# A change to a kernel

A Trainium2 kernel in Tile. Each change is traced through the code before it is run; then its result is given, and at the end why.

## The inputs

From the reference program:

~~~python
D_MODEL = 1024
BATCH = 1
SEQ = 256
DEPTH = 2
GRID_W = 64
CTX_LEN = 256
RW_HEADS = 6
RW_HEAD_DIM = 64
RW_WIDTH = 384
RW_DECAY_LORA = 64
RW_AAA_LORA = 64
RW_GATE_LORA = 128
RW_GN_EPS = 64e-5
S5_GROUPS = 16
S5_GROUP_CH = 16
S5_WIDTH = 256
S5_STATE = 64
S5_DT_MIN = 1e-3
S5_DT_MAX = 1e-1
ML_HEADS = 4
ML_HEAD_DIM = 96
ML_WIDTH = 384
ML_CHUNK = 64
ML_EPS = 1e-5
D_FF = 2816
N_BRANCH = 3
N_MOD = 9
LN_EPS = 1e-5
DEEPNORM_ALPHA = (2.0 * DEPTH) ** 0.25
DEEPNORM_BETA = (8.0 * DEPTH) ** -0.25
CONV_COLS = 3 * RW_WIDTH + 2 * ML_WIDTH
IN_SPLITS = (CONV_COLS, ML_WIDTH, ML_WIDTH, 4 * ML_HEADS, S5_WIDTH, RW_DECAY_LORA, RW_AAA_LORA, RW_GATE_LORA, N_BRANCH * D_MODEL)
IN_WIDTH = CONV_COLS + 2 * ML_WIDTH + 4 * ML_HEADS + S5_WIDTH + RW_DECAY_LORA + RW_AAA_LORA + RW_GATE_LORA + N_BRANCH * D_MODEL
kernel_name = 'hybrid_rwkv7_s5_mlstm_prefix_dit'
~~~

The reference program's inputs, by name, type and shape:

~~~text
x: float32 [1, 256, 1024]
c: float32 [1, 1024]
ctx: float32 [1, 256, 1024]
c_ctx: float32 [1024]
ada_w: float32 [2, 1024, 9216]
ada_b: float32 [2, 9216]
ln_g: float32 [2, 3, 1024]
ln_b: float32 [2, 3, 1024]
ffn_w_gate: float32 [2, 2, 1024, 2816]
ffn_w_up: float32 [2, 2, 1024, 2816]
ffn_w_down: float32 [2, 2, 2816, 1024]
w_in: float32 [2, 1024, 6288]
conv_w: float32 [2, 3, 3, 1920]
rw_w0: float32 [2, 2, 384]
rw_w_up: float32 [2, 2, 64, 384]
rw_a0: float32 [2, 2, 384]
rw_a_up: float32 [2, 2, 64, 384]
rw_g_up: float32 [2, 128, 384]
rw_k_k: float32 [2, 384]
rw_k_a: float32 [2, 384]
rw_r_k: float32 [2, 6, 64]
rw_gn_g: float32 [2, 384]
rw_gn_b: float32 [2, 384]
s5_a_re: float32 [2, 2, 16, 64]
s5_a_im: float32 [2, 2, 16, 64]
s5_log_dt: float32 [2, 2, 16]
s5_b_re: float32 [2, 2, 16, 64, 16]
s5_b_im: float32 [2, 2, 16, 64, 16]
s5_c_re: float32 [2, 2, 16, 16, 64]
s5_c_im: float32 [2, 2, 16, 16, 64]
s5_d: float32 [2, 256]
s5_glu_w: float32 [2, 256, 256]
s5_glu_b: float32 [2, 256]
ml_gate_b: float32 [2, 2, 2, 4]
ml_norm_g: float32 [2, 384]
up_rw: float32 [2, 384, 1024]
up_s5: float32 [2, 256, 1024]
up_ml: float32 [2, 384, 1024]
br_gate_b: float32 [2, 3072]
w_out: float32 [2, 1024, 1024]
~~~

## The kernel

This version passes the check below. Parts that the changes do not touch are left out, as marked.

~~~python
import numpy as np
import concourse.bass as bass
import concourse.tile as tile
from concourse import mybir
F32 = mybir.dt.float32
F32R = mybir.dt.float32r
AF = mybir.ActivationFunctionType
OP = mybir.AluOpType
AX = mybir.AxisListType.X
PSUM = bass.MemoryType.PSUM
DRAM = bass.MemoryType.DRAM
ALPHA = 4.0 ** 0.25
# ... lines 13 to 47 left out
def layout(i):
    i = {k: np.asarray(v) for k, v in i.items()}
# ... lines 50 to 117 left out
FILL = (
# ... lines 119 to 123 left out
class Net:
    def __init__(self, tc, I, out, dump=None):
        self.tc, self.nc, self.I, self.out = tc, tc.nc, I, out
# ... lines 127 to 139 left out
    def split(self, x, hi, lo, eng=None):
        nc = self.nc
        nc.scalar.activation(hi, x, AF.Copy)
# ... lines 143 to 174 left out
    def small(self, name="mx"):
        return self.pp.tile([128, 512], F32, name=name, tag="mx", bufs=self.pbufs[1])
    def prep(self, name):
        return self.pp.tile([128, 512], F32, name=name, tag="mp", bufs=self.pbufs[2])
    def rsqrt(self, x):
        self.nc.gpsimd.tensor_tensor(x, x, self.mhalf[:, :x.free_size()], op=OP.pow)
    def spread(self, out, col):
        c = col.to_broadcast([128, 128]) if col.free_size() == 1 else col
# ... lines 183 to 192 left out
    def load_silu_c(self, pool):
        nc = self.nc
        self.sc = pool.tile([128, 2, 1024], F32, name="sc", tag="sc", bufs=1)
        nc.scalar.dma_start(self.sc.rearrange("p v k -> p (v k)"), self.I["cv"].rearrange("v k -> (v k)").unsqueeze(0).to_broadcast([128, 2048]))
        nc.scalar.activation(self.sc, self.sc, AF.Silu)
    def ada_first(self, pool, c):
# ... lines 199 to 207 left out
        ps = self.small("ada")
# ... lines 209 to 216 left out
        def rest():
            r = pool.tile([128, 512], F32, name="adar", tag="adar", bufs=1)
            nc.vector.tensor_copy(r, ps)
            pt = self.small("adat")
# ... lines 221 to 238 left out
    def pivot(self):
        nc = self.nc
        pm = self.small("piv")
# ... lines 242 to 244 left out
    def norm_add(self, pool, py, m, v, gate):
        w = slice(256 * v, 256 * v + 256)
        self.nc.vector.scalar_tensor_tensor(self.t[:, m, w], py, gate, self.t[:, m, w], op0=OP.mult, op1=OP.add)
    def norm_sum(self, pool, m, v):
        nc = self.nc
        w = slice(256 * v, 256 * v + 256)
# ... lines 251 to 265 left out
    def norm_stats(self, pool, v):
# ... lines 267 to 269 left out
        pb = self.small("lnb")
# ... lines 271 to 284 left out
    def norm_end(self, pool, l, j, v, nxt, stats):
        nc = self.nc
        V, A = nc.vector, nc.scalar
        w = slice(256 * v, 256 * v + 256)
# ... lines 289 to 291 left out
        if nxt is None:
            for k in range(8):
                x = self.t[:, k, w]
                V.tensor_tensor(x, x, mean, op=OP.subtract)
                V.tensor_tensor(x, x, rstd, op=OP.mult)
                A.activation(x, x, AF.Identity, scale=lng[:, k:k + 1], bias=lnb[:, k:k + 1])
# ... lines 298 to 300 left out
        gs, bs = (pool.tile([128, 8], F32, name=n, tag=n, bufs=2) for n in ("gs", "bs"))
        ga = self.gap.tile([128, 16], F32, name="ga", tag="ga", bufs=2)
        nc.gpsimd.tensor_scalar(gs[:, 0:8], self.m(ln_, v, sc), 1.0, 1.0, op0=OP.add, op1=OP.mult)
        nc.gpsimd.tensor_tensor(bs[:, 0:8], gs[:, 0:8], lnb, op=OP.mult)
        nc.gpsimd.tensor_tensor(bs[:, 0:8], bs[:, 0:8], self.m(ln_, v, sh), op=OP.add)
        nc.gpsimd.tensor_tensor(gs[:, 0:8], gs[:, 0:8], lng, op=OP.mult)
        nc.gpsimd.tensor_scalar(ga[:, 0:8], lng, ALPHA, 0.0, op0=OP.mult, op1=OP.add)
        nc.gpsimd.tensor_scalar(ga[:, 8:16], lnb, self.nlb[:, 3 * l + j:3 * l + j + 1], ALPHA, op0=OP.add, op1=OP.mult)
        for k in range(8):
            x = self.t[:, k, w]
            V.tensor_tensor(x, x, mean, op=OP.subtract)
            V.tensor_tensor(x, x, rstd, op=OP.mult)
            u = pool.tile([128, 256], F32, name="lnu", tag="lnu", bufs=3)
            A.activation(u, x, AF.Identity, scale=gs[:, k:k + 1], bias=bs[:, k:k + 1])
# ... lines 315 to 330 left out
    def ffn(self, pool, l, j, vecs, gate, nxt, slots, ahead=None, rest=None):
        nc = self.nc
        tok = (256 * vecs[0], 512)
        both = len(vecs) == 2
# ... lines 335 to 337 left out
        def gate_up(f, W, r):
            a, b = r
            U = self.U(a, b)
            pg = self.dense("pg")
            self.mm3(pg[:, :b - a], W[0], U, K8)
            pu = self.dense("pu")
            self.mm3(pu[:, :b - a], W[1], U, K8)
            glu(f, r, pg, pu)
        def glu(f, r, pg, pu):
            a, b = r
            s = pool.tile([128, 512], F32, name="s", tag="tmp", bufs=3)
            nc.scalar.activation(s[:, a:b], pg[:, :b - a], AF.Silu)
            nc.vector.tensor_tensor(s[:, a:b], s[:, a:b], pu[:, :b - a], op=OP.mult)
# ... lines 351 to 354 left out
        def down(m, W, f0, f1, vs):
            a, b = 256 * vs[0], 256 * vs[-1] + 256
            py = self.dense("py")
            self.mm3(py[:, :b - a], W, lambda part, f: H[f][part][:, a:b], [(f - f0, f) for f in range(f0, f1)])
            for v in vs:
                self.norm_add(pool, py[:, 256 * v - a:256 * v - a + 256], m, v, hg[:, v, m:m + 1])
                if f1 == 22:
                    self.norm_sum(pool, m, v)
        for f0, f1 in ((0, 8), (8, 16), (16, 22)):
            f = f0
            if rest and f0 == 0:
                with self.pool("first") as ip:
                    then = self.ada_first(ip, 0)
                    W = [load(0)]
                    pp = [[self.dense(n) for n in ("pg", "pu")] for f in (0, 1)]
# ... lines 370 to 441 left out
    def s5_small(self, pool, l):
        nc, tt = self.nc, self.nc.vector.tensor_tensor
        ts = nc.vector.tensor_scalar
        T = lambda n: pool.tile([128, 16], F32, name=n, tag="s5" + n, bufs=1)
# ... lines 446 to 452 left out
        ts(lr, are, -1e-4, None, op0=OP.min)
        tt(th, aim, dt, op=OP.mult)
        tt(e, lr, dt, op=OP.mult)
# ... lines 456 to 458 left out
        tt(m4, rm, rm, op=OP.mult)
        tt(m4, m4, m4, op=OP.mult)
        ts(k, th, 1 / TWO_PI, MAGIC, op0=OP.mult, op1=OP.add)
        ts(k, k, -MAGIC, None, op0=OP.add)
# ... lines 463 to 488 left out
        ts(a, pw[:, 0, :, 1], -1.0, None, op0=OP.add)
        b = pw[:, 1, :, 1]
        tt(d, lr, lr, op=OP.mult)
        tt(e, aim, aim, op=OP.mult)
        tt(d, d, e, op=OP.add)
        nc.vector.reciprocal(d, d)
        tt(cr, a, lr, op=OP.mult)
        tt(e, b, aim, op=OP.mult)
        tt(cr, cr, e, op=OP.add)
        tt(cr, cr, d, op=OP.mult)
        tt(ci, b, lr, op=OP.mult)
        tt(e, a, aim, op=OP.mult)
        tt(ci, ci, e, op=OP.subtract)
        tt(ci, ci, d, op=OP.mult)
# ... lines 503 to 511 left out
        for q, (src, f) in enumerate(((0, 1.0), (0, -1.0), (1, -1.0))):
            ts(lc[:, q, 0], pw[:, src, 0:8, 1:5], f, None, op0=OP.mult)
            ts(lc[:, q, 1], pw[:, src, 8:16, 4:0:-1], f, None, op0=OP.mult)
        return ph[1], lb, lc, d8
    def s5_prep(self, pool, l, small, ada):
        ext = pool.tile([128, 2, 20, 32], F32, name="s5ext", tag="s5ext", bufs=1)
        self.nc.vector.memset(ext[:, :, 4:10], 0.0)
        ph, lb, lc, d8 = small
# ... lines 520 to 525 left out
        def double(t, n, m):
# ... lines 527 to 529 left out
            cn, sn = (t[:, r, :, n - 1:n].to_broadcast([128, 16, m]) for r in range(2))
# ... lines 531 to 554 left out
    def s5_pair(self, pool, l, i, ph, lb, lc, d8, ext):
        nc = self.nc
        st = {}
        T = lambda n, shape: pool.tile(shape, F32, name=n, tag=n, bufs=1)
        v2 = lambda x: x.rearrange("p (d i) k -> p d i k", d=2)[:, :, i]
        def angles():
# ... lines 561 to 566 left out
            lo = [v2(ph[0][:, r]).unsqueeze(2).to_broadcast(F) for r in range(2)]
            hi = [v2(ph[1][:, r]).unsqueeze(3).to_broadcast(F) for r in range(2)]
            for r, (x, y, op) in enumerate(((0, 1, OP.subtract), (1, 0, OP.add))):
                nc.scalar.activation(t[:, r, :, 0:16], v2(ph[0][:, r]), AF.Copy)
# ... lines 571 to 573 left out
        def tables():
            t = T("s5tab", [128, 4, 2, 128])
            z = lambda x: x.rearrange("p (s c) -> p s c", s=2)
            for q, (r, f) in enumerate(((0, 1.0), (1, -1.0), (1, 1.0), (1, -1.0))):
                nc.scalar.activation(t[:, q, 0], st["e"][:, r, 0], AF.Copy, scale=f)
                nc.scalar.activation(z(t[:, q, 1]), z(st["e"][:, r, 1])[:, :, ::-1], AF.Copy, scale=f)
# ... lines 580 to 585 left out
        w4 = lambda x: x.unsqueeze(3).to_broadcast(F)
        b4 = lambda x: x.unsqueeze(2).to_broadcast(F)
# ... lines 588 to 608 left out
        def turn():
            ps = self.small("s5s")
# ... lines 611 to 615 left out
            nc.scalar.activation(st["m"][:, 128:640], ps, AF.Copy)
        def within():
# ... lines 618 to 620 left out
            ps = self.small("s5k")
# ... lines 622 to 624 left out
            nc.scalar.activation(dg, ident[:, 96:128], AF.Copy, scale=d8[:, i:i + 1])
# ... lines 626 to 630 left out
            for s in range(4):
                for t in range(4):
                    q = 32 * (3 + s - t if t >= s else s - t)
                    nc.scalar.activation(st["m"][32 * s:32 * s + 32, 32 * t:32 * t + 32], ps[q:q + 32, 0:32] if t >= s else ps[q:q + 32, 32:64], AF.Copy)
            nc.scalar.dma_start(self.s5t[l][i][:, 0:1152], st["m"])
        return load, stack, lambda: (turn(), within()), angles, tables
    def exp_small(self, pool, out, x):
        ts, tt = self.nc.vector.tensor_scalar, self.nc.vector.tensor_tensor
# ... lines 639 to 641 left out
        ts(y, x, 88.0, -87.0, op0=OP.min, op1=OP.max)
        ts(n, y, 1.0 / LN2, MAGIC, op0=OP.mult, op1=OP.add)
        ts(n, n, -MAGIC, None, op0=OP.add)
        for c in (0.693359375, LN2 - 0.693359375):
            self.nc.vector.scalar_tensor_tensor(y, n, -c, y, op0=OP.mult, op1=OP.add)
        ts(p, y, 1.0 / 5040, 1.0 / 720, op0=OP.mult, op1=OP.add)
        for c in (1.0 / 120, 1.0 / 24, 1.0 / 6, 0.5, 1.0, 1.0):
            tt(p, p, y, op=OP.mult)
            ts(p, p, c, None, op0=OP.add)
        ts(n, n, 127.0, 8388608.0, op0=OP.add, op1=OP.mult)
        self.nc.vector.tensor_copy(i, n)
        tt(out, p, i.bitcast(F32), op=OP.mult)
    def sincos(self, e, sn, cs, x, t):
        A = self.nc.scalar
        e.tensor_scalar(x, x, PI_DN, -PI_DN, op0=OP.min, op1=OP.max)
        A.activation(sn, x, AF.Sin)
        A.activation(t, x, AF.Sin, scale=0.5)
# ... lines 659 to 678 left out
    def win(self, l, i, a=0, b=512, W=None, room=None):
        W = W or self.wtile(self.I["win"][l, i])
        ps = (room or self.dense)("pz")
        self.mm3(ps[:, :b - a], W, self.U(a, b), self.K8)
        return ps[:, :b - a]
    def win_halves(self, l, i, a, b=512):
        ps = self.dense("pz")
# ... lines 686 to 692 left out
    def mixer(self, l, pool):
        nc = self.nc
        A, G = nc.scalar, nc.gpsimd
# ... lines 696 to 720 left out
        def evac(i, ps):
            x = stage.tile([128, 512 - a0], F32, name="sg", tag="st", bufs=2)
            A.activation(x, ps, AF.Tanh, scale=0.5, bias=half[:, i:i + 1])
            A.dma_start(self.gates[i][:, a0:], x)
        rest = list(range(24))
        def products(ahead):
# ... lines 727 to 752 left out
            for g, i in enumerate(rest):
                ps = self.dense("pz")[:, :n]
# ... lines 755 to 761 left out
            for m in range(8):
                acc = self.um[:, m]
                for q in (1, 2):
                    sg = self.rp.tile([128, 256], F32, name="usg", tag="usg", bufs=2)
                    nc.sync.dma_start(sg, self.gates[8 * q + m][:, a0:])
                    pu = self.dense("pup")[:, :n]
                    yield from mm(pu, i, U, True, True)
                    i += 1
                    o = acc if q == 1 else sg
                    nc.vector.scalar_tensor_tensor(o, sg, 1.0, pu, op0=OP.add, op1=OP.mult)
                nc.vector.tensor_tensor(acc, acc, sg, op=OP.add)
        def take(i, ps, a, b):
            if i < 9:
                w = self.P("conv", 9, 9 * i)
                x = zp.tile([128, 512], F32, name="cz", tag="cz", bufs=3)
                A.activation(x[:, a:b], ps, AF.Copy)
                A.activation(z[i][:, a:b], ps, AF.Copy, scale=w[:, 4:5])
                self.conv(x, 128, w, z[i], range(a // 256, b // 256))
            elif i == 9:
                A.activation(wa[0][0:64, a:b], ps[0:64], AF.Tanh)
                A.activation(wa[1][64:128, a:b], ps[64:128], AF.Copy)
            elif i == 10:
                A.activation(gd[:, a:b], ps, AF.Tanh, scale=0.5)
                G.tensor_scalar(gd[:, a:b], gd[:, a:b], 1.0, 1.0, op0=OP.add, op1=OP.mult)
            elif i < 13:
                for q in range(4):
                    for t in range(4):
                        o = us[32 * t:32 * t + 32, 4 * (i - 11) + q, a // 4:b // 4]
                        (nc.vector.tensor_copy if t == 3 else lambda o, x: A.activation(o, x, AF.Copy))(o, ps[32 * q:32 * q + 32, t::4])
            else:
                x = stage.tile([128, 512], F32, name="st", tag="st", bufs=2)
                A.activation(x[:, a:b], ps, AF.Copy)
                A.dma_start(zml[i - 13 if i < 19 else 6][:, a:b], x[:, a:b])
        with self.pool(f"ml{l}") as mp:
            with self.pool(f"s5w{l}") as sw:
                us = sw.tile([128, 8, 128], F32, name="s5us")
                W = [self.nextw(self.I["win"][l, i]) for i in (11, 12)]
                for v in range(2):
                    for i, w in zip((11, 12), W):
                        a, b = 256 * v, 256 * v + 256
                        take(i, self.win(l, i, a, b, w, self.prep if v else None), a, b)
# ... lines 803 to 806 left out
            for y in range(2):
                tts = range(2, 4) if last and y else range(4)
                for t2 in (tts[:2], tts[2:]):
# ... lines 810 to 822 left out
                    for t in t2:
                        x = stage.tile([128, 512], F32, name="st", tag="st", bufs=2)
                        if y == 0:
                            A.activation(x[:, :384], pv[t][:, :384], AF.Copy)
                        else:
                            A.activation(x[:, :384], pv[t][:, :384], AF.Tanh, scale=0.5)
                        A.dma_start(zvo[:, y, t, :], x[:, :384])
            qk = [mp.tile([96, 512], F32, name=f"qk{i}") for i in range(8)]
            for i in range(8):
# ... lines 832 to 837 left out
                A.activation(o[:, a:], x[:, a:], AF.Copy, scale=w[:96, 4:5])
                self.conv(x, 96, w, o, st)
                th = mp.tile([128, 512], F32, name="th", tag="kw")[:96]
                A.activation(th[:, a:], o[:, a:], AF.Tanh, scale=0.5)
# ... lines 842 to 859 left out
        with self.pool(f"sb{l}", "right") as stage, self.pool(f"rw{l}") as rp:
            self.rp = rp
            if last:
                self.branches(rp, "am", 12, 256, 0)
            more = products(4)
            next(more)
            def filler(n):
                for _ in range(n):
                    next(more, None)
            self.rwkv(l, rp, z, wa, gd, outs, filler)
    def mlstm(self, l, pool, qk, zvo, pg, outs):
        nc = self.nc
        V, A, G, T = nc.vector, nc.scalar, nc.gpsimd, nc.tensor
        tt, ts = V.tensor_tensor, V.tensor_scalar
# ... lines 874 to 876 left out
        V.memset(vt[:, :, :, 96:97], 1.0)
# ... lines 878 to 882 left out
        for n in ("F", "a", "M", "bc", "iw"):
            rows[n] = pool.tile([R, 512], F32, name="g" + n)
            if n != "F":
                V.memset(rows[n], 0.0)
        F, a, M, bc, iw = rows.values()
        I, lf, m, em = a, F, bc, bc
        one = pool.tile([R, 256], F32, name="gone")
        V.memset(one, 1.0)
        V.memset(F, 0.0)
        bI = pool.tile([R, 1], F32, name="glbi")
        V.memset(bI, 0.0)
        for d in range(2):
            nc.sync.dma_start(F[32 * d:32 * d + 4, :], pg[32 * d:32 * d + 4, :])
            nc.sync.dma_start(I[32 * d:32 * d + 4, :], pg[64 + 32 * d:68 + 32 * d, :])
            nc.sync.dma_start(bI[32 * d:32 * d + 4], self.I["pm"][l][64 + 32 * d:68 + 32 * d, PM["glb"]:PM["glb"] + 1])
        A.activation(F, F, AF.Identity, bias=self.P("glb")[0:R])
        A.activation(I, I, AF.Identity, bias=bI)
        A.activation(M, F, AF.Abs)
        A.activation(M, M, AF.Exp, scale=-1.0)
        A.activation(M, M, AF.Ln, bias=self.cst[0:R, C_EPS + 2:C_EPS + 3])
        V.scalar_tensor_tensor(lf, F, 0.0, M, op0=OP.min, op1=OP.subtract)
        m0 = pool.tile([R, 4], F32, name="m0")
        V.memset(m0, 0.0)
        rd = [slice(0, 4), slice(32, 36)]
# ... lines 907 to 909 left out
        for s in range(2):
            for d in range(2):
                V.tensor_tensor_scan(seq(bc, d, s), one[rd[d]], seq(lf, d, s), 0.0, op0=OP.mult, op1=OP.add)
        tt(a, I, bc, op=OP.subtract)
        for s in range(2):
            for d in range(2):
                V.tensor_tensor_scan(seq(M, d, s), seq(a, d, s), seq(a, d, s), m0[rd[d], s:s + 1], op0=OP.max, op1=OP.max)
                if s == 0:
                    e = 0 if d else 255
                    tt(m0[rd[d], 1:2], M[rd[d], e:e + 1], bc[rd[d], e:e + 1], op=OP.add)
                    ts(m0[rd[d], 2:3], M[rd[d], e:e + 1], -1.0, None, op0=OP.mult)
        tt(m, bc, M, op=OP.add)
        A.activation(em, m, AF.Exp, scale=-1.0)
        for d in range(2):
            A.activation(iw[rd[d], 0:256], a[rd[d], 0:256], AF.Exp, bias=m0[rd[d], 2:3])
            A.activation(iw[rd[d], 256:512], M[rd[d], 256:512], AF.Exp, bias=m0[rd[d], 1:2], scale=-1.0)
        ts(M, M, -1.0, None, op0=OP.mult)
        pc = self.small("pcol")
# ... lines 928 to 932 left out
        A.activation(col.rearrange("p a b c -> p (a b c)"), pc[:, :12 * R], AF.Copy)
        c0 = pool.tile([96, 2, 4, 97], F32, name="c0")
        kw = pool.tile([128, 2, 2, 4, 96], F32, name="kw", tag="kw")
        for st in range(2):
            pk = self.prep("pk")
            for h in range(4):
                T.transpose(pk[:, 96 * h:96 * h + 96], qk[4 + h][:, 128 * st:128 * st + 128], ident[:96, :96])
            for d in range(2):
                tt(kw[:, d, st], pk[:, :384].rearrange("p (h c) -> p h c", h=4),
                   col[:, 2, st, 32 * d:32 * d + 4].unsqueeze(2).to_broadcast([128, 4, 96]), op=OP.mult)
        for d in range(2):
            pc0 = self.small("pc0")
# ... lines 945 to 947 left out
            A.activation(c0[:, d].rearrange("p h c -> p (h c)"), pc0[:96, :388], AF.Copy)
        for s in outs:
            hs = pool.tile([128, 2, 4, 96], F32, name="hs", tag="hs", bufs=1)
            S = slice(256 * s, 256 * s + 256)
            for h in range(4):
                sc = self.small("sc")
# ... lines 954 to 957 left out
                for d in range(2):
                    r = 32 * d + h
                    mb = self.prep("mb")
                    T.matmul(mb[:, :256], ident[0:R, r:r + 1].to_broadcast([R, 128]), M[:, S], start=True, stop=True)
                    x = pool.tile([128, 2, 256], F32, name="dm", tag="dm", bufs=2)
                    for st in range(2):
                        j0, j1 = ((0, 128 * st + 128) if d else (128 * st, 256))
                        ts(x[:, st, j0:j1], mb[:, j0:j1], col[:, 0, 2 * s + st, r:r + 1], 0.0, op0=OP.add, op1=OP.min)
                        A.activation(x[:, st, j0:j1], x[:, st, j0:j1], AF.Exp)
                        dg = x[:, st, 128 * st:128 * st + 128]
                        G.affine_select(dg, dg, pattern=[[-1 if d else 1, 128]], compare_op=OP.is_ge, fill=0.0, base=0,
# ... lines 969 to 971 left out
                po = self.small("po")
# ... lines 973 to 980 left out
                if s == 0:
                    A.activation(x, pr, AF.Copy)
                else:
                    pi = self.small("pi")
# ... lines 985 to 988 left out
                    tt(x, pir, col[:, 2, 2:4, h:h + 33:32].unsqueeze(3).to_broadcast([128, 2, 2, 97]), op=OP.mult)
                    tt(x, x, pr, op=OP.add)
                dn = pool.tile([128, 2, 2], F32, name="dn", tag="dn", bufs=2)
                ts(dn, x[:, :, :, 96], -1.0, None, op0=OP.mult)
                tt(dn, dn, x[:, :, :, 96], op=OP.max)
                V.scalar_tensor_tensor(dn, col[:, 1, 2 * s:2 * s + 2, h:h + 33:32], 2.0, dn, op0=OP.mult, op1=OP.max)
                V.reciprocal(dn, dn)
                tt(x[:, :, :, 0:96], x[:, :, :, 0:96], dn.unsqueeze(3).to_broadcast([128, 2, 2, 96]), op=OP.mult)
                tt(hs[:, :, h, :], x[:, :, 0, 0:96], x[:, :, 1, 0:96], op=OP.add)
            V.scalar_tensor_tensor(hs.rearrange("p t h c -> p (t h c)"), ot[:, 2 * s:2 * s + 2, :].rearrange("p t c -> p (t c)"), 1.0,
# ... lines 999 to 1002 left out
            V.tensor_reduce(mu, h3, axis=AX, op=OP.add)
            ts(mu, mu, 1.0 / 96, None, op0=OP.mult)
            B = lambda x: x.unsqueeze(2).to_broadcast([128, 8, 96])
# ... lines 1006 to 1008 left out
            V.tensor_reduce(mu, sq, axis=AX, op=OP.add)
            ts(mu, mu, 1.0 / 96, 4e-5, op0=OP.mult, op1=OP.add)
            self.rsqrt(mu)
            tt(h3, h3, B(mu), op=OP.mult)
            for ft in range(3):
                py = self.prep("pyt")
                for t in range(2):
                    T.transpose(py[:, 128 * t:128 * t + 128], hs[:, t].rearrange("p h c -> p (h c)")[:, 128 * ft:128 * ft + 128], ident)
                y = pool.tile([128, 256], F32, name="yml", tag="yml", bufs=2)
                A.activation(y, py[:, :256], AF.Copy, scale=self.P("mlg", 1, ft))
                nc.gpsimd.dma_start(self.Y[2 + ft][:, S], y)
    def s5(self, l, pool, us, outs):
        nc = self.nc
        V, A, G, T = nc.vector, nc.scalar, nc.gpsimd, nc.tensor
        tt, ts = V.tensor_tensor, V.tensor_scalar
# ... lines 1024 to 1030 left out
        for i in range(8):
# ... lines 1032 to 1039 left out
            pv = self.prep("s5v")
# ... lines 1041 to 1043 left out
            cos = tab[:, 0:1].to_broadcast([128, 2, 256])
# ... lines 1045 to 1049 left out
            mg = lambda d, n: rm[:, 8 * d + i:8 * d + i + 1].to_broadcast([128, n])
            for r in range(2):
                q = z[:, r, 128:192][:, ::-1]
                V.tensor_tensor_scan(q, mg(1, 64), q, 0.0, op0=OP.mult, op1=OP.add)
            for r in range(2):
                q = z[:, r, 0:128]
                V.tensor_tensor_scan(q, mg(0, 128), q, 0.0, op0=OP.mult, op1=OP.add)
            for r in range(2):
                q = z[:, r, 192:256][:, ::-1]
                V.tensor_tensor_scan(q, mg(1, 64), q, z[:, r, 128:129], op0=OP.mult, op1=OP.add)
# ... lines 1060 to 1063 left out
            py = self.small("s5y")
            T.matmul(py[:, c0:128], m[:, 0:128], us[:, i, c0:], start=True, stop=False)
# ... lines 1066 to 1068 left out
            for n, (d, a, b, o) in enumerate(moves):
                for r in range(2):
                    T.matmul(py[:, a:b], m[:, 128 + 256 * r + 128 * d:256 + 256 * r + 128 * d], x[:, r, 128 * d + a + o:128 * d + b + o],
                             start=False, stop=n == len(moves) - 1 and r == 1)
            for t in range(4):
                A.activation(y[32 * (i % 4):32 * (i % 4) + 32, i // 4, a0 + t::4], py[32 * t:32 * t + 32, c0:128], AF.Copy)
# ... lines 1075 to 1079 left out
        for mt in range(2):
            pq = self.small("pglu")
# ... lines 1082 to 1084 left out
            A.activation(sg[:, a0:], pq[:, a0:], AF.Tanh, scale=0.5, bias=glh[:, mt:mt + 1])
            ts(sg[:, a0:], sg[:, a0:], 0.5, 0.5, op0=OP.mult, op1=OP.add)
# ... lines 1087 to 1090 left out
    def head_rsqrt(self, sq, col, op, g, ind):
        ps = self.prep("phs")
# ... lines 1093 to 1098 left out
    def head_spread(self, out, col, f):
        for t in range(2):
            o = 6 * t + 2 * f
            for p in range(2):
                self.nc.tensor.matmul(out[64 * p:64 * p + 64, 128 * t:128 * t + 128], col[:, o + p:o + p + 1].to_broadcast([128, 64]),
                                      self.cst[:, C_ID:C_ID + 128], start=True, stop=True)
    def rwkv(self, l, pool, z, wa, gd, outs, filler):
        nc = self.nc
        V, A, G, T = nc.vector, nc.scalar, nc.gpsimd, nc.tensor
        tt, ts = V.tensor_tensor, V.tensor_scalar
# ... lines 1109 to 1120 left out
        mask = cst[:, C_MASK:C_MASK + 128].unsqueeze(1).to_broadcast([128, 4, 128])
        HP = [slice(0, 64), slice(64, 128)]
        QP = [[slice(64 * p + 32 * b, 64 * p + 32 * b + 32) for b in range(2)] for p in range(2)]
        Z = pool.tile([128, 6, 64], F32, name="zz", tag="zz", bufs=3)
        V.memset(Z, 0.0)
        E = [pool.tile([128, 4, 6, 64], F32, name=f"e{p}") for p in range(2)]
        gs = pool.tile([128, 384], F32, name="gsb")
        zt = pool.tile([128, 6, 64], F32, name="ztm")
        yk = pool.tile([128, 3, 256], F32, name="yk") if 0 in outs else None
        def keys(sp, s):
# ... lines 1131 to 1139 left out
            def scale():
                for f in range(3):
                    pn = self.prep("pn")
                    self.head_spread(pn, col, f)
                    tt(kn[:, f], kn[:, f], pn[:, :256], op=OP.mult)
            return kn, [squares, norms, scale]
        def gated(sp, s, name):
            gq = sp.tile([128, 3, 256], F32, name=name)
            gup = self.P("gup", 384)
            for f in range(3):
                pgg = self.small("pgg")
                T.matmul(pgg[:, :256], gup[:, 128 * f:128 * f + 128], gd[:, 256 * s:256 * s + 256], start=True, stop=True)
                A.activation(gq[:, f], pgg[:, :256], AF.Copy, scale=0.5)
            return gq
        def normed(sp, s, y, gq, bon):
            sq = sp.tile([128, 3, 256], F32, name="ysq", tag="ysq", bufs=1)
            col = sp.tile([128, 12], F32, name="ycol", tag="ycol", bufs=len(outs))
            def means():
                for f in range(3):
                    A.activation(gq[:, f], gq[:, f], AF.Copy, scale=self.P("gng", 1, f))
                self.dump(f"rw_y{l}{s}", y)
                for f in range(3):
                    pm = self.small("pym")
# ... lines 1163 to 1167 left out
            def scale():
                for f in range(3):
                    pm = self.prep("pyr")
# ... lines 1171 to 1175 left out
            return [means, norms, scale]
        first = None
        for s in range(2):
            full = s in outs
            fill = FILL[l][s]
            S = slice(256 * s, 256 * s + 256)
            w = 128 if full else 64
            KR, BT, AM, bon = {}, {}, {}, []
            WC = pool.tile([128, 4, 6], F32, name="WC", tag="WC", bufs=2)
            yf = pool.tile([128, 24, 64], F32, name="yf", tag="yf", bufs=1)
            G.memset(yf, 0.0)
            if s == 0:
                with self.pool(f"rwk{l}") as sp:
                    kn, todo = keys(sp, 0)
                    for f in todo:
                        f()
                        filler(fill["kn"])
            with self.pool(f"rwp{l}{s}") as sp:
# ... lines 1194 to 1202 left out
                def front(i):
                    d, f = divmod(i, 3)
                    pw = self.prep("pw")
# ... lines 1206 to 1209 left out
                    A.activation(sg, fl(pw[:, :256], d), AF.Tanh, scale=0.5, bias=self.half[:, 24 + i:25 + i])
                    A.activation(av, fl(pa, d), AF.Tanh, scale=0.5, bias=self.half[:, 30 + i:31 + i])
                    tanhs[i] = sg, av
                def mid(i):
                    d, f = divmod(i, 3)
                    sg, av = tanhs[i]
                    ts(sg, sg, 0.5, 0.5, op0=OP.mult, op1=OP.add)
                    cs, ex, e2 = X("cs", 2), X("ex"), X("e2")
                    V.tensor_tensor_scan(cs, seg, sg, 0.0, op0=OP.mult, op1=OP.add)
                    tt(ex, cs, sg, op=OP.subtract)
                    A.activation(e2, cs, AF.Exp, scale=CDEC, bias=cst[:, C_EPS + 3:C_EPS + 4])
                    A.activation(ex, ex, AF.Exp, scale=-CDEC)
                    A.activation(cs, cs, AF.Exp, scale=-CDEC)
                    if full and d == 0:
# ... lines 1224 to 1229 left out
                    V.scalar_tensor_tensor(av, av, 1.0, fl(kn[:, f], d), op0=OP.add, op1=OP.mult)
                    kr = pool.tile([128, 4, 2, 64], F32, name="kr", tag="kr", bufs=6)
                    KR[d, f] = kr
# ... lines 1233 to 1235 left out
                    tt(bk[HP[1], :, 0], c4(kd[HP[1]]), c4(e2[HP[1]]), op=OP.mult)
                    tt(bk[:, :, 2], c4(kd), c4(e2), op=OP.mult)
                    if full:
                        G.tensor_tensor(kr[:, :, 1], c4(fl(R[f][:, S], d)), c4(cs), op=OP.mult)
                    A.activation(WC[:, :, i], cs[:, 63:256:64], AF.Copy)
                    if full and d:
                        G.tensor_tensor(bon[f], bon[f], fl(kd, d), op=OP.add)
                        G.tensor_tensor(bon[f], bon[f], R[f][:, S], op=OP.mult)
                def back(i):
                    d, f = divmod(i, 3)
                    bk, kr = bks[i % 2], KR[d, f]
                    bt = pool.tile([128, 2, 4, 64], F32, name="btm", tag="btm", bufs=6)
                    BT[d, f] = bt
                    pA = [self.prep("pA") for p in range(2)]
                    by = [bk[:, :, 1 - p:3 - p].rearrange("p c a t -> p c (a t)") for p in range(2)]
                    k3 = kr.rearrange("p c a t -> p c (a t)")
                    for c in range(4):
                        for p in range(2):
                            T.matmul(pA[p][:, 128 * c:128 * c + w], by[p][HP[p], c], k3[HP[p], c, :w], start=True, stop=True)
                    for p in range(2):
                        am = pool.tile([128, 4, 128], F32, name="am", tag="am", bufs=12)
                        AM[d, f, p] = am
                        tt(am[:, :, :w], pA[p].rearrange("p (c t) -> p c t", c=4)[:, :, :w], mask[:, :, :w], op=OP.mult)
                        u = 12 * d + 4 * f
                        for b in range(2):
                            q = QP[p][b]
                            A.activation(nt[q, :, u:u + 4].rearrange("p t c -> p c t"), am[q, :, 32 * b:32 * b + 32], AF.Copy, scale=-1.0)
                    pt = self.prep("pt")
# ... lines 1264 to 1266 left out
                    A.activation(bt[:, 0], p4[:, 0], AF.Copy)
                    for p in range(2):
                        A.activation(bt[HP[p], 1], p4[HP[1 - p], 1], AF.Copy)
                def values(i):
                    d, f = divmod(i, 3)
                    v = VV[f][:, S]
                    if d:
                        v = pool.tile([128, 256], F32, name="vrev", tag="vrev", bufs=1)
                        A.activation(v, VV[f][:, S][:, ::-1], AF.Copy)
                    pv = self.small("pvt")
                    for c in range(4):
                        for p in range(2):
                            T.matmul(pv[HP[1 - p], 64 * c:64 * c + 64], v[HP[p], 64 * c:64 * c + 64], ident[HP[p], HP[p]],
                                     start=True, stop=True)
                    for p in range(2):
                        A.activation(E[p][HP[1 - p], :, i, :], pv[HP[1 - p], :256].rearrange("p (c t) -> p c t", c=4), AF.Copy)
                front(0)
                mid(0)
                front(1)
                for i in range(6):
                    if i < 5:
                        mid(i + 1)
                    if i < 4:
                        front(i + 2)
                    filler(fill["unit"])
                    back(i)
                    values(i)
                xp.__exit__(None, None, None)
            with self.pool(f"rws{l}{s}", "right") as sp:
                Q = lambda n, t=None: sp.tile([128, 32, 32], F32, name=n, tag=t or n)
                F = lambda x: x.rearrange("p a b -> p (a b)")
                lt, xs, xd = Q("lt"), Q("xs"), Q("xd")
                V.transpose(F(lt), F(nt))
                V.memset(xs, 0.0)
                V.memset(F(xs)[:, 0:1024:33], 1.0)
                parts = ((V, "sola", 0, SOLVE[0]), (V, "solb", SOLVE[0], SOLVE[1]), (G, "solc", SOLVE[1], 31))
                for t in range(31):
                    n = 31 - t
                    filler(fill["step"] if t < fill["steps"] else 0)
                    work = []
                    for e, k, c0, c1 in parts:
                        most = max((31 - i) * (min(c1, i + 1) - c0) for i in range(31))
                        c1 = min(c1, t + 1)
                        if c1 > c0:
                            m = c1 - c0
                            x = sp.tile([128, most], F32, name=k, tag=k, bufs=1)[:, :n * m]
                            work.append((e, c0, c1, m, x.rearrange("p (n m) -> p n m", n=n)))
                    for e, c0, c1, m, x in work:
                        e.tensor_tensor(x, lt[:, t + 1:32, t:t + 1].to_broadcast([128, n, m]), xs[:, t:t + 1, c0:c1].to_broadcast([128, n, m]), op=OP.mult)
                    for e, c0, c1, m, x in work:
                        e.tensor_tensor(xs[:, t + 1:32, c0:c1], xs[:, t + 1:32, c0:c1], x, op=OP.add)
                yd = Q("yd", "lt")
                V.transpose(F(yd), F(xs))
                V.transpose(xd, xs.rearrange("p t j -> p j t"))
                for p in range(2):
                    for b in range(2):
                        A.activation(yf[QP[p][b], :, 32 * b:32 * b + 32], yd[QP[p][b], :, 0:24].rearrange("p t u -> p u t"), AF.Copy)
                zs = sp.tile([128, 24, 32], F32, name="zs", tag="zs")
                filler(fill["inv"])
                for g in range(2):
                    pz = self.small("pzz")
                    for n in range(12):
                        u = 12 * g + n
                        for p in range(2):
                            T.matmul(pz[QP[p][1], 32 * n:32 * n + 32], AM[g, n // 4, p][QP[p][0], n % 4, 32:64], xd[QP[p][0], :, u],
                                     start=True, stop=True)
                    for p in range(2):
                        A.activation(zs[QP[p][1], 12 * g:12 * g + 12, :].rearrange("p u t -> p (u t)"), pz[QP[p][1], :384], AF.Copy)
                filler(fill["inv"])
                for g in range(2):
                    pz = self.small("pzy")
                    for n in range(12):
                        u = 12 * g + n
                        for p in range(2):
                            T.matmul(pz[QP[p][0], 32 * n:32 * n + 32], zs[QP[p][1], u, :], yd[QP[p][1], :, u], start=True, stop=True)
                    for p in range(2):
                        A.activation(yf[QP[p][0], 12 * g:12 * g + 12, 32:64], pz[QP[p][0], :384].rearrange("p (u t) -> p u t", t=32),
                                     AF.Copy, scale=-1.0)
            with self.pool(f"rwc{l}{s}", "right") as sp:
                todo = []
                if s == 0:
                    kn, todo = keys(sp, 1)
                elif first:
                    todo = normed(sp, 0, yk, gated(sp, 0, "gqk"), first)
                if full:
# ... lines 1352 to 1426 stand in the diff
                    continue
                for f in normed(sp, 1, y, gq, bon):
                    f()
                    filler(fill["yn"])
                filler(1000)
                if s == 1 and 0 in outs:
                    self.new_u()
                    self.branches(pool, "am", 12, 0, 0)
                for v, y in ((1, y),) if l else ((0, yk), (1, y)):
                    w = slice(0, 256) if l else slice(256 * v, 256 * v + 256)
                    for f in range(3):
                        self.split(y[:, f], self.uh[:, f, w], self.ul[:, f, w])
                    self.dump(f"yk{l}{v}", y)
    def branches(self, pool, tag, bufs, a, o):
        for k in range(3, 8):
            x = pool.tile([128, 512 - a], F32, name="ystg", tag=tag, bufs=bufs)
            self.nc.sync.dma_start(x, self.Y[k - 3][:, a:])
            w = slice(o, o + 512 - a)
            self.split(x, self.uh[:, k, w], self.ul[:, k, w])
    def merge(self, l, pool, vecs, nxt, ahead):
        nc = self.nc
        a, b = 256 * vecs[0], 512
        n = b - a
        for k in (0, 4):
            nc.sync.dma_start(self.t[:, k:k + 4, a:b], self.res[k:k + 4, :, a:b].rearrange("k p t -> p k t"))
        for k in range(8):
            self.residual(self.t[:, k, a:b], self.ga, k)
        U = self.U(*((0, 256) if len(vecs) == 1 else (0, 512)))
        ym = []
        for m in range(8):
            one = len(vecs) == 1
            wu = self.weights(self.I["up"][l, m][:, :3 if one else 8, :].rearrange("p k c -> p (k c)"), (3 if one else 8, 128))
            acc = pool.tile([128, 512], F32, name="macc", tag="macc", bufs=2)
            for q, (k0, k1) in enumerate(UP[:1] if one else UP):
                sg = pool.tile([128, 512], F32, name="msg", tag="msg", bufs=3)
                nc.sync.dma_start(sg[:, a:b], self.gates[8 * q + m][:, a:b])
                pu = self.dense("pup")
                self.mm3(pu[:, :n], wu, U, [(k, k) for k in range(k0, k1)])
                o = acc if q == 0 else sg
                nc.vector.scalar_tensor_tensor(o[:, a:b], sg[:, a:b], 1.0, pu[:, :n], op0=OP.add, op1=OP.mult)
                if q:
                    nc.vector.tensor_tensor(acc[:, a:b], acc[:, a:b], sg[:, a:b], op=OP.add)
            if one:
                nc.vector.tensor_tensor(acc[:, a:b], acc[:, a:b], self.um[:, m], op=OP.add)
            h = pool.tile([128, 512], F32R, name=f"mh{m}")
            o = pool.tile([128, 512], F32R, name=f"mo{m}")
            self.split(acc[:, a:b], h[:, a:b], o[:, a:b])
            ym.append((h, o))
        hg = pool.tile([128, 2, 8], F32, name="hg", tag="hg", bufs=1)
        for v in vecs:
            nc.vector.tensor_scalar(hg[:, v], self.m(l, v, 5), 0.5, None, op0=OP.mult)
        def out(m, W, vs):
            a, b = 256 * vs[0], 256 * vs[-1] + 256
            po = self.dense("pout")
            self.mm3(po[:, :b - a], W, lambda part, k: ym[k][part][:, a:b], self.K8)
            for v in vs:
                self.norm_add(pool, po[:, 256 * v - a:256 * v - a + 256], m, v, hg[:, v, m:m + 1])
                self.norm_sum(pool, m, v)
        wo = lambda m: self.wtile(self.I["wo"][l, m])
        if len(vecs) == 1:
            for m in range(8):
                out(m, wo(m), vecs)
            self.new_u()
            self.norm_end(pool, l, 1, 1, nxt, self.norm_stats(pool, 1))
            return
        for m in range(4):
            out(m, wo(m), vecs)
        self.last(pool, l, 1, vecs, nxt, ahead, wo, lambda m, w, v: out(m, w, (v,)))
    def run(self):
        tc, nc = self.tc, self.nc
        self.ada_done = {(0, o) for o in range(16)}
        with self.pool("wb", "right") as self.wb, self.pool("const") as cp, self.pool("u") as self.up_, tc.tile_pool(name="dram", bufs=1, space=DRAM) as self.dp:
            self.cst = cp.tile([128, NC], F32, name="cst")
            self.pa = cp.tile([128, NPA], F32, name="pa")
            self.mod = [cp.tile([128, 2, 72], F32, name=f"mod{l}") for l in range(2)]
            self.s5m = [cp.tile([128, 16], F32, name=f"s5m{l}") for l in range(2)]
            self.s5t = [self.dp.tile([8, 128, 2176], F32, name=f"s5t{l}") for l in range(2)]
            self.mhalf = cp.tile([128, 16], F32, name="mhalf")
            nc.gpsimd.memset(self.mhalf, -0.5)
            self.nlb = cp.tile([128, 6], F32, name="nlb")
            self.sums, self.prev, self.gap, self.ahead = {}, {}, cp, []
            up = lambda l, j: [self.I[n][l, j, 0] for n in ("wg", "wu")]
            for l in range(2):
# ... lines 1510 to 1512 left out
                with self.pool(f"fs{l}") as sp, self.pool(f"fa{l}") as fp:
                    small = []
                    gp = self.pool(f"fg{l}")
                    def rest():
# ... lines 1517 to 1523 left out
                        self.s5_prep(p, l, small, ada)
                    def early():
                        small.extend(self.s5_small(sp, l))
# ... lines 1527 to 1560 left out
    def first(self, pool, k):
# ... lines 1562 to 1566 left out
        for v in range(2):
            w = slice(256 * v, 256 * v + 256)
# ... lines 1569 to 1573 left out
    def bias_means(self, pool):
# ... lines 1575 to 1579 left out
        pl = self.small("lb")
        nc.tensor.matmul(pl[:, 0:6], self.cst[:, C_ONE:C_ONE + 128], ls, start=True, stop=True)
        nc.vector.tensor_copy(self.nlb, pl[:, 0:6])
def kernel(**inputs):
    import concourse.bacc as _bacc
    from concourse.bass_utils import run_bass_kernel_spmd as _run
    arrays = {f"in_{k}_dram": v for k, v in layout(inputs).items()}
    nc = _bacc.Bacc("TRN2", target_bir_lowering=False, num_devices=1)
    I = {k[3:-5]: nc.dram_tensor(k, v.shape, mybir.dt.from_np(v.dtype), kind="ExternalInput").ap() for k, v in arrays.items()}
# ... lines 1589 to 1594 left out
~~~

## The check

Each version is built for the chip and then run in the instruction-level simulator with its race detector on. The run must end, and the outputs must be finite and agree with the reference within bounds. A version can fail by a data race, a semaphore race, a deadlock, NaN or inf, wrong values, a read of memory that it has not written, or a refusal by the build. The simulator fills memory that was never written with NaN and refuses most reads of bytes that still belong to an earlier tile. Tile gives a tile its slot at its first write; tiles of one tag take their slots in the order in which the code first writes them, while other ready work may be reordered; a deadlock over slots is found when the kernel is built. The race detector takes semaphore waits and drains, with what follows from them, as order. Queue order serves between TensorE's matmuls and transposes, except in the row-tile case below; on another engine it does not order a compute instruction's write after an earlier compute instruction's read, whatever the distance. It also counts as data races, when nothing orders them, two engines on one PSUM bank and 32-partition quadrant, reads included; two matmuls from different row tiles of one tiling mode into one bank and quadrant; and two Pool instructions in which different Q7 cores both read or both write the same 16 partitions, the cores being counted from each operand's start partition. A wait on an engine's compute instruction covers its earlier compute instructions. Most reads of SBUF or PSUM bytes last written under another tensor's name are refused, padding included.

## Change 1, to the kernel above

~~~diff
--- before.py
+++ after.py
@@ -1352,75 +1352,84 @@
                     ys = sp.tile([128, 2, 3, 256], F32, name="ysm")
                     y = sp.tile([128, 3, 256], F32, name="yn") if s else yk
                     gq = gated(sp, s, "gq")
-                    for f in range(3):
+                    def bonus(f):
                         pb = self.small("pbon")
                         T.matmul(pb[:, :256], brk[:, f], bon[f], start=True, stop=True)
                         tt(bon[f], VV[f][:, S], pb[:, :256], op=OP.mult)
                         V.scalar_tensor_tensor(bon[f], bon[f], self.P("gnb", 1, f), gq[:, f], op0=OP.add, op1=OP.mult)
-                for (d, f, p), am in AM.items():
-                    V.tensor_copy(am[HP[p], :, 0:64], KR[d, f][HP[p], :, 0, :])
+                    for f in range(3):
+                        bonus(f)
                 D2 = lambda x: x.rearrange("p i t -> p (i t)")
-                def out_(c, Z):
-                    py = self.small("pY")
-                    for i in range(6):
-                        for p in range(2):
-                            o = py[HP[p], 64 * i:64 * i + 64]
-                            T.matmul(o, Z[HP[p], i, :], KR[i // 3, i % 3][HP[p], c, 1, :], start=True, stop=False)
-                            T.matmul(o, E[p][:, c, i, :], AM[i // 3, i % 3, p][:, c, 64:128], start=False, stop=True)
+                PAIRS = [(i, p) for i in range(6) for p in range(2)]
+                G64 = lambda x, i: x[:, 64 * (i % 3):64 * (i % 3) + 64]
+                def values_part(c):
+                    pg = [self.small("pG"), self.prep("pG")]
+                    for i, p in PAIRS:
+                        T.matmul(G64(pg[i // 3], i)[HP[p]], AM[i // 3, i % 3, p][HP[1 - p], c, 0:64], E[p][HP[1 - p], c, i, :],
+                                 start=i % 3 == 0, stop=i % 3 == 2 and c == 0)
+                    return pg
+                def first_part():
+                    if s == 0:
+                        return values_part(0)
+                    pg = [self.small("pG"), self.prep("pG")]
+                    for p in range(2):
+                        V.tensor_copy(E[p][HP[p], 0], Z[HP[p]])
+                    for i, p in PAIRS:
+                        am = AM[i // 3, i % 3, p]
+                        A.activation(am[HP[p], 0, 0:64], KR[i // 3, i % 3][HP[p], 0, 0, :], AF.Copy)
+                        T.matmul(G64(pg[i // 3], i)[HP[p]], am[:, 0, 0:64], E[p][:, 0, i, :], start=True, stop=True)
+                    return pg
+                def state_part(c, Z):
+                    py = self.prep("pY")
+                    for i, p in PAIRS:
+                        T.matmul(py[HP[p], 64 * i:64 * i + 64], Z[HP[p], i, :], KR[i // 3, i % 3][HP[p], c, 1, :], start=i == 0, stop=False)
+                    return py
+                def rows_part(c, py):
+                    for i, p in PAIRS:
+                        T.matmul(py[HP[p], 64 * i:64 * i + 64], E[p][:, c, i, :], AM[i // 3, i % 3, p][:, c, 64:128], start=False, stop=i == 5)
                     p4 = py[:, :384].rearrange("p (d f t) -> p d f t", d=2, f=3)
                     A.activation(ys[:, 0, :, 64 * c:64 * c + 64], p4[:, 0], AF.Copy)
                     A.activation(ys[:, 1, :, 192 - 64 * c:256 - 64 * c][:, :, ::-1], p4[:, 1], AF.Copy)
-                late = None
+                I3 = [slice(0, 3), slice(3, 6)]
+                pg = None
                 for c in range(4):
-                    pg, pu, pz = ((lambda x: [x[:, 0:256], x[:, 256:512]])(self.small(n)) for n in ("pG", "pU", "pZ"))
-                    Zn = Z
-                    if c:
-                        Zn = pool.tile([128, 6, 64], F32, name="zz", tag="zz", bufs=3)
-                    I3 = [slice(0, 3), slice(3, 6)]
-                    for g in range(2):
-                        for p in range(2):
-                            if c:
-                                tt(E[p][HP[p], c, I3[g]], zt[HP[p], I3[g]], wc[HP[p], I3[g]], op=OP.mult)
-                            else:
-                                V.tensor_copy(E[p][HP[p], c, I3[g]], Z[HP[p], I3[g]])
-                        for f in range(3):
-                            for p in range(2):
-                                T.matmul(pg[g][HP[p], 64 * f:64 * f + 64], AM[g, f, p][:, c, 0:64], E[p][:, c, 3 * g + f, :], start=True, stop=True)
-                        if c:
-                            tt(Zn[:, I3[g]], zt[:, I3[g]], wc[:, I3[g]], op=OP.mult)
-                    Z = Zn
-                    filler(fill["g"])
-                    for g in range(2):
-                        A.activation(gs[:, 192 * g:192 * g + 192], pg[g][:, :192], AF.Copy)
-                        for f in range(3):
-                            i = 3 * g + f
-                            for p in range(2):
-                                T.matmul(pu[g][HP[p], 64 * f:64 * f + 64], yf[HP[p], 12 * g + 4 * f + c, :], gs[HP[p], 64 * i:64 * i + 64],
-                                         start=True, stop=True)
-                    filler(fill["u"])
-                    for g in range(2):
-                        A.activation(D2(E[0][HP[0], c, I3[g]]), pu[g][HP[0], :192], AF.Copy, scale=-1.0)
-                        ts(D2(E[1][HP[1], c, I3[g]]), pu[g][HP[1], :192], -1.0, None, op0=OP.mult)
-                        for f in range(3):
-                            for p in range(2):
-                                T.matmul(pz[g][HP[p], 64 * f:64 * f + 64], BT[g, f][:, p, c, :], E[p][:, c, 3 * g + f, :], start=True, stop=True)
-                    wc = WC[:, c, :].unsqueeze(2).to_broadcast([128, 6, 64])
-                    for g in range(2):
-                        tt(D2(zt[:, I3[g]]), pz[g][:, :192], D2(Z[:, I3[g]]), op=OP.add)
-                    if full:
-                        if late:
-                            out_(*late)
-                        late = (c, Z)
-                    filler(fill["z"])
+                    more = s == 0 or c < 3
+                    with self.tc.manual_schedule(engines={mybir.EngineType.PE}):
+                        pG = pg or first_part()
+                        for i, p in PAIRS if c else ():
+                            T.matmul(G64(pG[i // 3], i)[HP[p]], KR[i // 3, i % 3][HP[p], c, 0, :], Z[HP[p], i, :], start=False, stop=i % 3 == 2)
+                        filler(fill["g"])
+                        A.activation(gs[:, :192], pG[0][:, :192], AF.Copy)
+                        V.tensor_copy(gs[:, 192:], pG[1][:, :192])
+                        pu = [self.small("pU"), self.prep("pU")]
+                        for i, p in PAIRS:
+                            T.matmul(pu[p][HP[p], 64 * i:64 * i + 64], yf[HP[p], 4 * i + c, :], gs[HP[p], 64 * i:64 * i + 64], start=True, stop=True)
+                        if full:
+                            py = state_part(c, Z)
+                        if c < 3:
+                            pg = values_part(c + 1)
+                        filler(fill["u"])
+                        A.activation(D2(E[0][HP[0], c]), pu[0][HP[0], :384], AF.Copy, scale=-1.0)
+                        ts(D2(E[1][HP[1], c]), pu[1][HP[1], :384], -1.0, None, op0=OP.mult)
+                        if more:
+                            pz = self.small("pZ")
+                            for i, p in PAIRS:
+                                T.matmul(pz[HP[p], 64 * i:64 * i + 64], BT[i // 3, i % 3][:, p, c, :], E[p][:, c, i, :], start=True, stop=True)
+                        if full:
+                            rows_part(c, py)
+                        if more:
+                            Zn = pool.tile([128, 6, 64], F32, name="zz", tag="zz", bufs=3)
+                            for g in range(2):
+                                tt(D2(zt[:, I3[g]]), pz[:, 192 * g:192 * g + 192], D2(Z[:, I3[g]]), op=OP.add)
+                                tt(Zn[:, I3[g]], zt[:, I3[g]], WC[:, c, I3[g]].unsqueeze(2).to_broadcast([128, 3, 64]), op=OP.mult)
+                            Z = Zn
+                        filler(fill["z"])
                     if c and todo:
                         todo.pop(0)()
                 if s == 0:
-                    Z = pool.tile([128, 6, 64], F32, name="zz", tag="zz", bufs=3)
-                    tt(Z, zt, wc, op=OP.mult)
                     self.dump(f"rw_z{l}", Z)
                 if not full:
                     continue
-                out_(*late)
                 tt(y, ys[:, 0], ys[:, 1], op=OP.add)
                 if s == 0:
                     first = bon
~~~

### Trace

1. The diff, in order.
- `bonus(f)`: the loop body becomes a function called for f = 0..2; same `pb` (tag "mx"), same operands.
- Removed: `V.tensor_copy(am[HP[p], :, 0:64], KR...)` for all c.
- New `values_part(c)`: `pg = [small, prep]` (tags "mx", "mp"); matmuls with lhsT `AM[HP[1-p], c, 0:64]`, rhs `E[p][HP[1-p], c, i]`, out `G64(...)[HP[p]]`.
- New `first_part()`: for s = 0 it is `values_part(0)`; for s = 1 it copies Z into `E[p][HP[p], 0]` and KR into `am[HP[p], 0, 0:64]`, then runs K = 128 matmuls.
- `out_` is split into `state_part` and `rows_part`; `py` moves to tag "mp", with `start=i == 0`.
- The c loop runs under `manual_schedule` for PE. New matmuls `KR[HP[p], c, 0]` × `Z[HP[p], i]` add into `pG`. `pu` is one tile per p. `pz` is one tile of 384 columns. `Zn` is formed at the end of the trip.
- Removed: the last `tt(Z, zt, wc)` and `out_(*late)`.

2. Arithmetic. The old `pg` was a K = 128 product: rows HP[p] gave KR·Z, and rows HP[1-p] gave AM·values. The new code forms the values half in `values_part` and adds the KR·Z half for c ≥ 1. For s = 0, c = 0, Z is the memset zero, so dropping that half is exact. For s = 1, c = 0, `first_part` rebuilds the old form. Z carries over: `more` is true at s = 0, c = 3, so `Zn = (pz + Z) * WC[:, 3]` replaces the removed line. `yf` index: 12g + 4f + c = 4i + c with i = 3g + f. `pz` columns 64i match `192 * g` slices. The arithmetic is preserved.

3. Written bits in `pg`. The Trainium skill, "PSUM — Partial Sum Buffer", states that a start clears the bits of the bank on the quadrants written, and that a matmul without start overwrites where the bit is clear. In `pg[0]`: (0,0) starts on partitions 0-63, (0,1) starts on 64-127, then i = 1, 2 overwrite columns 64-191 on clear bits. The KR·Z matmuls then add. No second start falls between them, so the sums are right. `py` follows the same pattern: starts at i = 0 for each p, columns up to 384, then `rows_part` adds.

4. First reads. Does anything read `am[HP[p], c, 0:64]` now that the copy is gone? `values_part` reads only HP[1-p], written by `tt(am[:, :, :w], ...)` with w ≥ 64. `first_part` reads all 128 rows at c = 0 after its own copy. `E[p][HP[p], c]` is written by the negated copies of `pu` before `pz` and `rows_part` read it. `gs` takes columns 0-191 of both `pG`, all written on 128 partitions. `pu[p]` is read only on HP[p], the half written. No unwritten read appears.

5. Row tiles in `pG`, trip c = 1. A 64-row operand starting at partition 0 or 64 sets the row tile, and the output start sets the column tile. Writes into `pg[0]`:
- `values_part(1)`, issued in trip 0: p = 0 has rows 64-127, out 0-63; p = 1 has rows 0-63, out 64-127.
- KR·Z, issued in trip 1: p = 0 has rows 0-63, out 0-63; p = 1 has rows 64-127, out 64-127.

So quadrants 0-1 of one bank are written from row tile 64 and then from row tile 0, both 64×64 tilings, onto the same columns. The same skill page states that different row tiles may not access one bank at the same time and that software must synchronise them. The check does not accept queue order across row tiles. Is there a wait in between?

6. PE instructions between the two groups, s = 0, trip 0: `filler(fill["u"])`, the `pz` matmuls, `rows_part` if full, `filler(fill["z"])`. The `pz` matmuls read `E[p][:, c]`, so they wait on the ScalarE and VectorE copies of `pu`. Those copies wait on the `pu` matmuls, which stand before `values_part(c + 1)`. That chain covers PE work up to `pu` only, not `values_part`.

7. A second chain exists. The KR·Z matmul reads `Z[HP[p], i]`, which is `Zn`. `Zn` is written by `tt(Zn[:, I3[g]], zt..., WC...)`, which follows `tt(D2(zt...), pz[...], ...)`, which waits on the `pz` matmuls. Under the manual PE order, `pz` is issued after `values_part(c + 1)`. A wait on an engine's compute instruction covers its earlier compute instructions. Thus values_part(1) → pz → VectorE `zt`, `Zn` → KR·Z of trip 1. `values_part(c + 1)` runs for c < 3, where `more` is true, so `pz` exists in trips 0, 1, 2 for both s. Step 5's suspicion closes on `tt(D2(zt[:, I3[g]]), pz[...])`, given that the PE keeps code order. The body of `manual_schedule` is not printed.

8. Other PE pairs in one bank.
- Within `values_part`, KR·Z and `state_part`, p = 0 and p = 1 use different row tiles but write different quadrants (0-1 against 2-3).
- `state_part` (K = 64) and `rows_part` (K = 128) share quadrants of `py` but are different tiling modes. The check's rule names one tiling mode.
- `pu[0]` and `pu[1]` are separate tiles.
- Slot reuse: a new tile's first write follows the release of the old tile, which waits on its ScalarE or VectorE reader, which waited on the old matmuls.

9. Two engines on one bank. ScalarE reads `pG[0]` and VectorE reads `pG[1]`: separate tiles. ScalarE reads `pu[0]` and VectorE `pu[1]`: separate again. `pz` is read by VectorE only, `py` by ScalarE only. Each VectorE op has one PSUM input. Copies out are fp32 SBUF writes.

10. SBUF hazards. The copy into `am[HP[p], 0, 0:64]` and into `E[p][HP[p], 0]` are tile accesses that Tile tracks. In `first_part` the matmul reads `E[p][:, 0]`, and the later negated copy overwrites HP[p]; it waits on `pu`, which is after those matmuls on PE.

11. Slots, full trip c = 1. Tag "mp" first writes: `pG[1]` (from the trip before, freed by the `gs` copy), `pu[1]`, `py`, `pg[1]`. `pu[1]` is freed by `ts(D2(E[1]...))`, which needs only the `pu` matmuls. `py` is freed after `rows_part`. `pg[1]` is written while `py` is open, so two slots are needed: `pu[1]` in A, `py` in B after the `gs` copy, `pg[1]` in A after the `ts`. That wait has no cycle. Tag "mx": `pG[0]`, `pu[0]`, `pg[0]`, `pz`; `pz` is written while `pg[0]` is open, so two are needed: `pu[0]` A, `pg[0]` B, `pz` A after the ScalarE copy. Two "mp" are supported by `pA = [self.prep("pA") for p in range(2)]` with interleaved writes. The values of `pbufs` are left out. The filler uses `self.dense`, a different tag.

12. The `todo` items after c = 1 and c = 2 run while `pg[0]` and `pg[1]` hold one slot each. `scale` takes one `prep` at a time, `means` one `small` at a time; each is freed by its own reader. One spare slot per tag serves. The bodies of `squares`, `norms` are left out. Tag "zz" has 3 slots with Z and Zn live.

13. Weighing. No fault is certain from the printed lines. The riskiest new access is the KR·Z matmul into `pG` from the other row tile; it is ordered through `Z`, by `tt(D2(zt[:, I3[g]]), pz[:, 192 * g:192 * g + 192], ...)`. Remaining risks are the unprinted slot counts and the unprinted schedule context. The forecast is a pass.

Verdict before the run: it passes the check (chance of passing: 66 in 100).

### Result

The version passed the check. It also gave the right result on a Trainium2 chip.

## Why change 1 passed

A near version failed with a data race:

~~~text
PsumBankConflict: PSUM bank conflict (core 0): PE WRITE(pG_9385) and the earlier PE WRITE(pG_9385) both use PSUM bank 5, partitions 0-31, and nothing orders them: the earlier instruction is PE instruction #4085 and engine PE is only synchronized with PE instructions through #4079. PSUM collision: two Tensor Engine matmuls from different row tiles (stationary operands at SBUF partitions 64 and 0, tiling mode 64x64) write the same PSUM bank quadrant (partitions 0-63 and 0-63) without ordering. The PE array runs different row tiles of one tiling mode concurrently; on trn2 this is NRT error 1004 (PSUM_COLLISION) at 4 or more fp32 columns per matmul and silently wrong sums at 1-2 columns.
[cut]
~~~

From that version to this one:

~~~diff
--- before.py
+++ after.py
@@ -1358,5 +1358,5 @@
                         tt(bon[f], VV[f][:, S], pb[:, :256], op=OP.mult)
                         V.scalar_tensor_tensor(bon[f], bon[f], self.P("gnb", 1, f), gq[:, f], op0=OP.add, op1=OP.mult)
-                    for f in range(3 - s):
+                    for f in range(3):
                         bonus(f)
                 D2 = lambda x: x.rearrange("p i t -> p (i t)")
@@ -1367,5 +1367,16 @@
                     for i, p in PAIRS:
                         T.matmul(G64(pg[i // 3], i)[HP[p]], AM[i // 3, i % 3, p][HP[1 - p], c, 0:64], E[p][HP[1 - p], c, i, :],
-                                 start=i % 3 == 0, stop=i % 3 == 2 and not (s or c))
+                                 start=i % 3 == 0, stop=i % 3 == 2 and c == 0)
+                    return pg
+                def first_part():
+                    if s == 0:
+                        return values_part(0)
+                    pg = [self.small("pG"), self.prep("pG")]
+                    for p in range(2):
+                        V.tensor_copy(E[p][HP[p], 0], Z[HP[p]])
+                    for i, p in PAIRS:
+                        am = AM[i // 3, i % 3, p]
+                        A.activation(am[HP[p], 0, 0:64], KR[i // 3, i % 3][HP[p], 0, 0, :], AF.Copy)
+                        T.matmul(G64(pg[i // 3], i)[HP[p]], am[:, 0, 0:64], E[p][:, 0, i, :], start=True, stop=True)
                     return pg
                 def state_part(c, Z):
@@ -1385,8 +1396,6 @@
                     more = s == 0 or c < 3
                     with self.tc.manual_schedule(engines={mybir.EngineType.PE}):
-                        pG = pg or values_part(c)
-                        if s and c == 0:
-                            bonus(2)
-                        for i, p in PAIRS if s or c else ():
+                        pG = pg or first_part()
+                        for i, p in PAIRS if c else ():
                             T.matmul(G64(pG[i // 3], i)[HP[p]], KR[i // 3, i % 3][HP[p], c, 0, :], Z[HP[p], i, :], start=False, stop=i % 3 == 2)
                         filler(fill["g"])
~~~

The exposed place is `pG`. With p = 0, `values_part` writes partitions 0-63 of a `pg` bank from operands at `HP[1 - p]` (SBUF partition 64). The `KR`·`Z` matmul adds to the same quadrants from `HP[p]` (partition 0). Both are 64x64 tilings. The rule stands in the message and in the Trainium skill, "PSUM — Partial Sum Buffer": different row tiles of one tiling mode need synchronisation on one bank and quadrant.

For c = 1, 2, 3 the order comes through `Z`. `Zn` derives from `tt(D2(zt[:, I3[g]]), pz[...], ...)`, which waits on the `pz` matmuls of the trip before, and these follow that trip's `values_part` call, which opened this `pG`, under `manual_schedule`.

At s = 1, c = 0 that chain is absent, since `Z` was finished in the s = 0 pass. The near version ran `values_part(c)` and then the `KR` loop under `if s or c`. Its message names two writes of one `pG` from partitions 64 and 0 into partitions 0-63. The two versions issue different `pG` matmuls only at s = 1, c = 0, and this version passes, so the pair is that trip's. `bonus(2)` in between likely waited on no PE instruction late enough.

Here `for i, p in PAIRS if c else ():` skips the loop at c = 0, and `first_part` forms the s = 1 product as one 128-row matmul per pair. The chip run of this version was right; no chip run of the near version is shown.

The trace in hindsight. Step 7 decided it, by the chain `values_part(c)` → `pz` of trip c - 1 → `zt`, `Zn` → `KR`·`Z` of trip c, for c = 1, 2, 3. Step 2 treated `first_part` as arithmetic only; no step stated that `if c else ()` with `first_part` removes the row-tile pair at s = 1, c = 0, where that chain is absent. Step 7 rested on the unprinted `manual_schedule`, step 11 on the left-out `pbufs`, step 12 on the left-out `squares` and `norms`. The pass settles these: the build found no slot deadlock and the detector accepted the order.

To carry over. When one accumulation into a PSUM bank and quadrant is split between matmuls from different row tiles of one tiling mode, find for every trip an explicit drain of TensorE between the groups, or a wait (here through another engine) on a PE compute instruction at or after the last matmul of the first group. Check the first trip separately, where the carried operand was ready earlier and gives no such wait.
